# A change to a kernel

A Trainium2 kernel in Tile. Each change is traced through the code before it is run; then its result is given, and at the end why.

## The inputs

From the reference program:

~~~python
D_MODEL = 1024
BATCH = 1
SEQ = 512
DEPTH = 1
DEC_BATCH = 1
DEC_SEQ = 1024
PAST_LEN = 128
D_MIX = D_MODEL
D_ATTN = D_MIX // 2
D_POOL = D_MIX - D_ATTN
HEAD_DIM = 64
N_HEADS = D_ATTN // HEAD_DIM
N_KV_HEADS = 2
GROUP = N_HEADS // N_KV_HEADS
D_Q = N_HEADS * HEAD_DIM
D_KV = N_KV_HEADS * HEAD_DIM
POOL_WINDOWS = (2, 4, 8, 16)
N_POOL_GROUPS = len(POOL_WINDOWS)
POOL_GROUP_DIM = D_POOL // N_POOL_GROUPS
D_IN = D_Q + 2 * D_KV + D_POOL
D_FF = 4 * D_MODEL
GRID_W = 64
ROPE_THETA = 10000.0
Q_BLOCK = 128
EPS = 1e-6
N_MOD = 6
kernel_name = "hymba_attn_pool_encoder"
_first_inputs = setup_inputs
_drawn_inputs = setup_inputs
def setup_inputs(seed: int = 0) -> dict:
    key = jax.random.key(seed)
    ks = jax.random.split(key, 20)
    f32 = jnp.float32
    def nrm(k, shape, scale):
        return jax.random.normal(k, shape, f32) * scale
    def gain(k, shape):
        return 1.0 + 0.02 * jax.random.normal(k, shape, f32)
    return {
        "x_prompt": nrm(ks[0], (BATCH, SEQ, D_MODEL), 1.0),
        "x_sample": nrm(ks[1], (DEC_BATCH, DEC_SEQ, D_MODEL), 1.0),
        "c_prompt": nrm(ks[2], (BATCH, D_MODEL), 1.0),
        "c_sample": nrm(ks[3], (DEC_BATCH, D_MODEL), 1.0),
        "w_ada": nrm(ks[4], (DEPTH, D_MODEL, N_MOD * D_MODEL), 0.5 * D_MODEL ** -0.5),
        "b_ada": nrm(ks[5], (DEPTH, N_MOD * D_MODEL), 0.01),
        "g_pre_mix": gain(ks[6], (DEPTH, D_MODEL)),
        "g_post_mix": gain(ks[7], (DEPTH, D_MODEL)),
        "g_pre_mlp": gain(ks[8], (DEPTH, D_MODEL)),
        "g_post_mlp": gain(ks[9], (DEPTH, D_MODEL)),
        "w_in": nrm(ks[10], (DEPTH, D_MODEL, D_IN), D_MODEL ** -0.5),
        "g_q": gain(ks[11], (DEPTH, HEAD_DIM)),
        "g_k": gain(ks[12], (DEPTH, HEAD_DIM)),
        "w_pool": nrm(ks[13], (DEPTH, N_POOL_GROUPS, POOL_GROUP_DIM, POOL_GROUP_DIM), POOL_GROUP_DIM ** -0.5),
        "pool_scale": gain(ks[14], (DEPTH, D_POOL)),
        "w_out": nrm(ks[15], (DEPTH, D_MIX, D_MODEL), D_MIX ** -0.5),
        "w_ff1": nrm(ks[16], (DEPTH, D_MODEL, D_FF), D_MODEL ** -0.5),
        "w_ff2": nrm(ks[17], (DEPTH, D_FF, D_MODEL), D_FF ** -0.5),
    }
def setup_inputs(seed=0):
    import zlib
    import numpy as np
    out = dict(_first_inputs(seed))
    spreads = {}
    factors = {'b_ada': 3.901,
     'g_pre_mix': 8.0,
     'g_post_mix': 23.143,
     'g_pre_mlp': 98.729,
     'g_post_mlp': 105.773,
     'g_q': 118.64,
     'g_k': 121.396,
     'pool_scale': 68.161}
    for name, (base, spread) in spreads.items():
        noise = np.random.default_rng([zlib.crc32(name.encode()), seed]).standard_normal(out[name].shape)
        drawn = base * np.exp(spread * noise) if base else spread * noise
        out[name] = __import__('jax').numpy.asarray(drawn.astype(out[name].dtype))
    for name, factor in factors.items():
        out[name] = (out[name] * factor).astype(out[name].dtype)
    return out
def setup_inputs(seed=0):
    import zlib
    import numpy as np
    out = dict(_drawn_inputs(seed))
    spreads = {}
    factors = {'g_pre_mlp': 2.675, 'g_post_mlp': 2.771, 'g_q': 8.0, 'g_k': 8.0}
    for name, (base, spread) in spreads.items():
        noise = np.random.default_rng([zlib.crc32(name.encode()), seed]).standard_normal(out[name].shape)
        drawn = base * np.exp(spread * noise) if base else spread * noise
        out[name] = __import__('jax').numpy.asarray(drawn.astype(out[name].dtype))
    for name, factor in factors.items():
        out[name] = (out[name] * factor).astype(out[name].dtype)
    return out
~~~

## The kernel

This version passes the check below. Parts that the changes do not touch are left out, as marked.

~~~python
from contextlib import ExitStack
import concourse.bass as bass
import concourse.tile as tile
from concourse import mybir
from concourse._compat import with_exitstack
F32 = mybir.dt.float32
F32R = mybir.dt.float32r
I32 = mybir.dt.int32
BF16 = mybir.dt.bfloat16
AF = mybir.ActivationFunctionType
AL = mybir.AluOpType
AX = mybir.AxisListType
PSUM = bass.MemoryType.PSUM
KB = 8
NFB = 32
EPS = 1e-6
MAGIC = float(0x5F3759DF)
V_GPM, V_GQM, V_GPL, V_GQL, V_PS, V_B, V_C = 0, 8, 16, 24, 32, 36, 84
NV = 100
def weave(fg, bgs):
    credit = [0.0] * len(bgs)
    for _ in fg:
        for i, (bg, rate) in enumerate(bgs):
            credit[i] += rate
            while credit[i] >= 1.0:
                credit[i] -= 1.0
                next(bg, None)
def drain(g):
    for _ in g:
        pass
def chain(*gs):
    for g in gs:
        yield from g
@with_exitstack
def hymba_encoder_layer(ctx, tc, xp, xs, ns_, vec, gqk, rope, edge, ident_in, w_ada_c,
                        w_in_k, w_in, w_pool, w_out, w_ff1, w_ff2, yp, ys):
    nc = tc.nc
    T = {0: 512, 1: 1024}
    NH = {0: 1, 1: 2}
    X = {0: xp, 1: xs}
    Y = {0: yp, 1: ys}
    def open_pool(name, bufs=1, **kw):
        g = tc.tile_pool(name=name, bufs=bufs, reuse_waits="tile", **kw)
        p = g.__enter__()
        return p, (lambda: g.__exit__(None, None, None))
    def open_each(prefix, n, **kw):
        ps = [open_pool(f"{prefix}{i}", **kw) for i in range(n)]
        def close():
            for _, c in reversed(ps):
                c()
        return [p for p, _ in ps], close
    const = ctx.enter_context(tc.tile_pool(name="const", bufs=1))
    rpool = ctx.enter_context(tc.tile_pool(name="rpool", bufs=2))
    st_p = ctx.enter_context(tc.tile_pool(name="stats", bufs=2))
    dram = ctx.enter_context(tc.tile_pool(name="dram", bufs=1, space=bass.MemoryType.DRAM))
    ps_mm = ctx.enter_context(tc.tile_pool(name="ps_mm", bufs=2, space=PSUM))
    ps_m = ctx.enter_context(tc.tile_pool(name="ps_m", bufs=1, space=PSUM))
# ... lines 58 to 60 left out
    q_d = {c: dram.tile([4, 64, 2, 2, T[c]], F32, name=f"q_d{c}") for c in (0, 1)}
    a_d = {c: dram.tile([4, 2, 2, 64, T[c]], F32, name=f"a_d{c}") for c in (0, 1)}
    p_d = {c: dram.tile([4, 128, T[c]], F32, name=f"p_d{c}") for c in (0, 1)}
    u_d = dram.tile([4, 128, 1024], F32, name="u_d")
    f_d = dram.tile([7, 14, 128, 512], F32, name="f_d")
    fl_d = dram.tile([2, 4, 128, 512], F32, name="fl_d")
    s1_d = dram.tile([16, 128, 512], F32, name="s1_d")
    x1_d = {c: dram.tile([8, 128, T[c]], F32, name=f"x1_d{c}") for c in (0, 1)}
    dma = nc.sync.dma_start
    put = nc.scalar.dma_start
    vt = const.tile([128, NV], F32, name="vt")
    dma(vt, vec)
    ident = const.tile([128, 128], F32, name="ident")
    dma(ident, ident_in)
    ones = const.tile([128, 128], F32, name="ones")
    nc.vector.memset(ones, 1.0)
    mod = const.tile([128, 48, 2], F32, name="mod")
    a_mix = const.tile([128, KB, 2], F32, name="a_mix")
    a_mlp = const.tile([128, KB, 2], F32, name="a_mlp")
    gg_mix = const.tile([128, KB, 2], F32, name="gg_mix")
    gg_mlp = const.tile([128, KB, 2], F32, name="gg_mlp")
    edge_t = const.tile([128, 4, 2, 8], F32, name="edge_t")
    wp = const.tile([128, 4, 128], F32, name="wp")
    def bvec(off, n):
        return vt[:, off:off + n].unsqueeze(2).to_broadcast([128, n, 2])
    sc = const.tile([128, 2, KB], F32, name="sc")
# ... lines 87 to 91 left out
    def load_raw(src, n=1024):
        r = rpool.tile([128, 1024], F32, tag="raw", name="raw")
        dma(r[:, :n], src)
        return r
    wp_ = [None]
    def load_w(src, n=1024, dst=None):
        r = load_raw(src, n)
        if dst is None:
            fh, fl = (wp_[0].tile([128, 1024], F32R, tag=t, name=t)[:, :n] for t in ("wh", "wl"))
        else:
            fh, fl = dst()
        nc.scalar.activation(out=fh, in_=r[:, :n], func=AF.Copy)
        nc.vector.tensor_tensor(fl, r[:, :n], fh.bitcast(F32), AL.subtract)
        return tuple(f.rearrange("p (k m) -> p k m", m=128) for f in (fh, fl))
    w_seq = []
    w_ready = []
    AHEAD = 2
    def next_w():
        while w_seq and len(w_ready) < AHEAD + 1:
            w_ready.append(load_w(*w_seq.pop(0)))
        return w_ready.pop(0)
    def mm_tile():
        return ps_mm.tile([128, 512], F32, tag="mm", name="mm")
    def block(ps, wh, wl, acts, ks=range(KB)):
        for i, k in enumerate(ks):
            ah, al = acts[k]
            nc.tensor.matmul(ps, lhsT=wh[:, k, :], rhs=ah, start=(i == 0), stop=False)
            nc.tensor.matmul(ps, lhsT=wh[:, k, :], rhs=al, start=False, stop=False)
            nc.tensor.matmul(ps, lhsT=wl[:, k, :], rhs=ah, start=False, stop=(i == len(ks) - 1))
            if i % 2 or i == len(ks) - 1:
                yield
    def rsqrt_small(out, ms, shape, pool, tag):
        t = pool.tile(shape, F32, tag=tag + "t", name="rs_t")
        nc.vector.tensor_scalar(out.bitcast(I32), ms.bitcast(I32), -0.5, MAGIC, op0=AL.mult, op1=AL.add)
        for _ in range(3):
            nc.vector.tensor_tensor(t, out, out, AL.mult)
            nc.vector.scalar_tensor_tensor(t, t, -0.5, ms, op0=AL.mult, op1=AL.mult)
            nc.vector.scalar_tensor_tensor(out, t, 1.5, out, op0=AL.add, op1=AL.mult)
    def norm_bc(ms, n=4, keep=False):
        rs = st_p.tile([128, n], F32, tag="nv_rs", name="nv_rs")
        rsqrt_small(rs, ms, [128, n], st_p, "nv")
        r = ps_m.tile([128, n * 128], F32, tag="m", name="nv_r")
        for j in range(n):
            nc.tensor.matmul(r[:, j * 128:(j + 1) * 128], lhsT=rs[:, j:j + 1].to_broadcast([128, 128]),
                             rhs=ident, start=True, stop=True)
        if keep:
            return r
        rt = st_p.tile([128, n * 128], F32, tag="nv_R", name="nv_R")
        nc.scalar.activation(out=rt, in_=r, func=AF.Copy)
        return rt
    def square_sums(m, sq, first, last):
        n = m.shape[1]
        for j in range(n):
            nc.tensor.matmul(m[:, j:j + 1], lhsT=sq[:, j * 128:(j + 1) * 128], rhs=ones[:, 0:1],
                             start=first and j == 0, stop=last and j == n - 1)
    def sums_tile(n=4):
        return ps_m.tile([128, 512], F32, tag="m", name="nv_m")[:, 0:n]
    def norm_sums(m, keep=False):
        n = m.shape[1]
        ms = st_p.tile([128, n], F32, tag="nv_ms", name="nv_ms")
        nc.vector.tensor_scalar(ms, m, 1.0 / 1024.0, EPS, op0=AL.mult, op1=AL.add)
        return norm_bc(ms, n, keep)
    def norm_vec(sqs, keep=False):
        m = sums_tile(sqs[0].shape[1] // 128)
        for i, sq in enumerate(sqs):
            square_sums(m, sq, i == 0, i == len(sqs) - 1)
        return norm_sums(m, keep)
    def sumsq_add(ss, src, m, eng):
        sq = ss if m == 0 else st_p.tile([128, 512], F32, tag="sq", name="sq")[:, :src.shape[-1]]
        nc.scalar.activation(out=sq, in_=src, func=AF.Square)
        if 0 < m < KB - 1:
            eng.tensor_tensor(ss, ss, sq, AL.add)
        return sq
    def modulate(xt, R, a, sh, hh, hl, pin=False, eng=None):
        (eng or nc.vector).tensor_tensor(xt, xt, R, AL.mult)
        ins = nc.scalar.activation(out=xt, in_=xt, func=AF.Identity, bias=sh, scale=a)
        if pin:
            tc.keep_in_program_order(ins)
        nc.scalar.activation(out=hh, in_=xt, func=AF.Copy)
        nc.vector.tensor_tensor(hl, xt, hh.bitcast(F32), AL.subtract)
    def gemv_part(c, jb, r, cb, out):
        return nc.vector.tensor_tensor_reduce(out=out, in0=r, in1=cb, op0=AL.mult, op1=AL.add,
                                              scale=1.0, scalar=0.0, accum_out=mod[:, jb, c:c + 1])
    def mod_mix(c, k):
        mc = mod[:, k:k + 9:8, c]
        nc.vector.tensor_tensor(mc, mc, vt[:, V_B + k:V_B + k + 9:8], AL.add)
        nc.vector.scalar_tensor_tensor(a_mix[:, k, c:c + 1], mod[:, 8 + k, c:c + 1], 1.0,
                                       vt[:, V_GPM + k:V_GPM + k + 1], op0=AL.add, op1=AL.mult)
    def gemv_done(c, j0):
        mc = mod[:, j0:j0 + 8, c]
        nc.vector.tensor_tensor(mc, mc, vt[:, V_B + j0:V_B + j0 + 8], AL.add)
        if j0 == 16:
            nc.vector.tensor_tensor(gg_mix[:, :, c], mc, vt[:, V_GQM:V_GQM + 8], AL.mult)
        if j0 == 32:
            nc.vector.scalar_tensor_tensor(a_mlp[:, :, c], mc, 1.0, vt[:, V_GPL:V_GPL + 8],
                                           op0=AL.add, op1=AL.mult)
        if j0 == 40:
            nc.vector.tensor_tensor(gg_mlp[:, :, c], mc, vt[:, V_GQL:V_GQL + 8], AL.mult)
    def gemv_cols(c, cb, lo=16, hi=48, pool=None):
        late = []
        for jb in range(lo, hi):
# ... lines 193 to 197 left out
            else:
                r = pool.tile([128, 1024], F32, tag="g", name="g", bufs=2)
# ... lines 200 to 208 left out
    def make_cb(c, cb, pool=None, tag="m"):
        for hf in range(2):
            m = (pool or ps_m).tile([128, 512], F32, tag=tag, name="cbm")
            for k in range(4):
                kb = hf * 4 + k
                nc.tensor.matmul(m[:, k * 128:(k + 1) * 128],
                                 lhsT=sc[:, c, kb:kb + 1].to_broadcast([128, 128]), rhs=ident,
                                 start=True, stop=True)
            nc.scalar.activation(out=cb[:, hf * 512:(hf + 1) * 512], in_=m, func=AF.Copy)
    attc, attc_close = open_pool("attc", side="right")
    inp, inp_close = open_pool("inp", side="right")
    attp, attp_close = open_pool("attp", side="right")
    pq, pq_close = open_pool("pq", side="right")
    pd, pd_close = open_pool("pd", side="right")
    pc, pc_close = open_each("pc", 3, side="right")
    pa, pa_close = open_pool("pa")
    pb, pb_close = open_each("pb", KB)
    ac = {0: attp, 1: attc}
    vst = {c: ac[c].tile([128, T[c] // 128, 2, 2, 64], F32R, name=f"vst{c}") for c in (1, 0)}
    kst = {c: ac[c].tile([128, 2, T[c]], F32, name=f"kst{c}") for c in (1, 0)}
    cb0 = inp.tile([128, 1024], F32, name="cb0")
    tabs = inp.tile([128, 4, 8, 64], F32, name="tabs")
    def tmp(name, tag):
        return inp.tile([128, 512], F32, tag=tag, name=name, bufs=2)
    def setup_rest():
        dma(edge_t, edge)
        dma(wp.rearrange("p g d -> p (g d)"), w_pool)
        gt = tmp("gt", "y")
        dma(gt[:, 0:128], gqk.partition_broadcast(128))
        nc.vector.tensor_scalar(gt[:, 0:64], gt[:, 0:64], 0.125, None, op0=AL.mult)
        cst = tmp("cs", "t2")
        dma(cst, rope)
        cs = cst.rearrange("p (a b d) -> p a b d", a=2, b=8)
        def gb(lo):
            return gt[:, lo:lo + 32].unsqueeze(1).to_broadcast([128, 8, 32])
        yield
        for qk in range(2):
            o = 64 * qk
            nc.vector.tensor_tensor(tabs[:, 2 * qk, :, 0:32], cs[:, 0], gb(o), AL.mult)
            nc.vector.tensor_tensor(tabs[:, 2 * qk, :, 32:64], cs[:, 0], gb(o + 32), AL.mult)
            nc.vector.scalar_tensor_tensor(tabs[:, 2 * qk + 1, :, 0:32], cs[:, 1], -1.0, gb(o + 32),
                                           op0=AL.mult, op1=AL.mult)
            nc.vector.tensor_tensor(tabs[:, 2 * qk + 1, :, 32:64], cs[:, 1], gb(o), AL.mult)
            yield
    R_t = {}
    h_t = {}
    n_post = [0]
    s2 = ps_s.tile([128, 1024], F32, tag="s", name="s2")
    def pre_norm(hf):
        ms = st_p.tile([128, 4], F32, tag="pn_ms", name="pn_ms")
        for j in range(4):
            x = raw_tile()
            dma(x, ns_[hf * 4 + j])
            nc.scalar.activation(out=x, in_=x, func=AF.Square, accum_out=ms[:, j:j + 1])
            yield
        nc.vector.tensor_scalar(ms, ms, 1.0 / 1024.0, EPS, op0=AL.mult, op1=AL.add)
        R_t[1, hf] = norm_bc(ms)
        yield
    def raw_tile():
        return rpool.tile([128, 1024], F32, tag="raw", name="raw")
    def make_h(c, hf, pool):
        R = R_t[c, hf]
        xs2 = []
        def load():
            k = 2 * len(xs2)
            x2 = inp.tile([128, 1024], F32, tag="g", name="g", bufs=2) if hf and k < 4 else raw_tile()
            x2 = x2.rearrange("p (k t) -> p k t", k=2)
            dma(x2, X[c][k:k + 2, :, hf * 512:(hf + 1) * 512].rearrange("k p t -> p k t"))
            xs2.append(x2)
        if hf:
            load()
            load()
        for k in range(KB):
            if hf == 0:
                mod_mix(c, k)
            hh = pool[k].tile([128, 512], F32R, name=f"hh{hf}_{k}")
            hl = pool[k].tile([128, 512], F32R, name=f"hl{hf}_{k}")
            if k // 2 == len(xs2):
                load()
            x2 = xs2[k // 2]
            modulate(x2[:, k % 2], R, a_mix[:, k, c:c + 1], mod[:, k, c:c + 1], hh, hl,
                     eng=nc.vector)
            h_t[c, hf, k] = (hh, hl)
            yield
    def evac(ps, t=None):
        t = inp.tile([128, 528], F32, tag="pl", name="xT", bufs=3)[:, :512] if t is None else t
        nc.scalar.activation(out=t, in_=ps, func=AF.Copy)
        return t
    def natural(xT, pool=None, tag="t", out=None):
        t = (pool or ps_t).tile([128, 512], F32, tag=tag, name="nat") if out is None else out
        for j in range(4):
            nc.tensor.transpose(t[:, j * 128:(j + 1) * 128], xT[:, j * 128:(j + 1) * 128], ident)
        return t
    def qk_post(c, hf, xT, blk):
        is_q = blk < 4
        n_post[0] += 1
        t = natural(xT, ps_m, "m") if n_post[0] % 2 else natural(xT, out=s2[:, 512:1024])
        yield
        sq = st_p.tile([128, 512], F32, tag="sq", name="sqh")
        nc.scalar.activation(out=sq, in_=t, func=AF.Square)
        ms = st_p.tile([128, 8], F32, tag="qms", name="qms")
        nc.vector.tensor_reduce(ms, sq.rearrange("p (g d) -> p g d", d=64), AX.X, AL.add)
        nc.vector.tensor_scalar(ms, ms, 1.0 / 64.0, EPS, op0=AL.mult, op1=AL.add)
        rs = st_p.tile([128, 8], F32, tag="qrs", name="qrs")
        rsqrt_small(rs, ms, [128, 8], st_p, "q")
        yield
        y = tmp("y", "y")
        nc.vector.tensor_tensor(y.rearrange("p (g d) -> p g d", d=64), t.rearrange("p (g d) -> p g d", d=64),
                                rs.unsqueeze(2).to_broadcast([128, 8, 64]), AL.mult)
        b0 = hf * 4
        tC = tabs[:, 0 if is_q else 2, b0:b0 + 4, :].unsqueeze(2).to_broadcast([128, 4, 2, 64])
        tS = tabs[:, 1 if is_q else 3, b0:b0 + 4, :].unsqueeze(2).to_broadcast([128, 4, 2, 64])
        t2 = tmp("t2", "t2")
        y4, b4 = (z.rearrange("p (j h d) -> p j h d", j=4, h=2) for z in (y, t2))
        nc.vector.tensor_tensor(b4[:, :, :, 0:32], y4[:, :, :, 32:64], tS[:, :, :, 0:32], AL.mult)
        nc.vector.tensor_tensor(b4[:, :, :, 32:64], y4[:, :, :, 0:32], tS[:, :, :, 32:64], AL.mult)
        nc.vector.tensor_tensor(y4, y4, tC, AL.mult)
        nc.vector.tensor_tensor(y, y, t2, AL.add)
        yield
        tt = natural(y)
        hl = inp.tile([128, 2, 512], F32R, tag="rh", name="rh", bufs=2)
        nc.scalar.activation(out=hl[:, 0], in_=tt, func=AF.Copy)
        nc.vector.tensor_tensor(hl[:, 1], tt, hl[:, 0].bitcast(F32), AL.subtract)
        sl = slice(hf * 512, (hf + 1) * 512)
        if is_q:
            for h in range(2):
                put(q_d[c][blk, :, h, :, sl], hl[h * 64:h * 64 + 64].bitcast(F32))
        else:
            for p in range(2):
                for h in range(2):
                    put(kst[c][p * 64:p * 64 + 64, h, sl], hl[h * 64:h * 64 + 64, p].bitcast(F32))
        yield
    def v_post(c, hf, xT):
        t = natural(xT)
        tv = t.rearrange("p (j h d) -> p j h d", j=4, h=2)
        vh = vst[c][:, hf * 4:hf * 4 + 4, :, 0, :]
        vl = vst[c][:, hf * 4:hf * 4 + 4, :, 1, :]
        nc.scalar.activation(out=vh, in_=tv, func=AF.Copy)
        nc.vector.tensor_tensor(vl, tv, vh.bitcast(F32), AL.subtract)
        yield
    u_t = {}
    def u_evac(ps, g):
        u = pq.tile([128, 8 + 512 + 8], F32, name=f"up{g}")
        nc.gpsimd.memset(u[:, 0:8], 0.0)
        nc.gpsimd.memset(u[:, 520:528], 0.0)
        u_t[g] = u
        nc.scalar.activation(out=u[:, 8:520], in_=ps, func=AF.Copy)
    def u_load(g, f, u):
        lo, hi = (8, 528) if f == 0 else (0, 520)
        e = 0 if f == 0 else 520
        nc.gpsimd.memset(u[:, e:e + 8], 0.0)
        dma(u[:, lo:hi], u_d[g, :, f * 512 + lo - 8:f * 512 + hi - 8])
    def u_post(c, g, buf=None):
        w = 2 << g
        hw = w // 2
        for f in range(NH[c]):
            if c:
                u, nx = buf
                u_load(g, f, u)
                yield
            else:
                u = u_t[g]
                nx = inp.tile([128, 528], F32, tag="pl", name="pl", bufs=3)
            cur, off, width, step = u, 8 - hw, 512 + w - 1, 1
            for lv in range(g + 1):
                width -= step
                nc.vector.tensor_tensor(nx[:, :width], cur[:, off:off + width],
                                        cur[:, off + step:off + step + width], AL.add)
                cur, off = nx, 0
                step *= 2
                yield
            mx = u[:, 8:520]
            ends = []
            if f == 0:
                ends.append((0, hw, 0))
            if f == NH[c] - 1 and hw > 1:
                ends.append((513 - hw, 512, 1))
            for lo, hi, e in ends:
                nc.vector.tensor_tensor(cur[:, lo:hi], cur[:, lo:hi], edge_t[:, g, e, 0:hi - lo], AL.mult)
            nc.vector.scalar_tensor_tensor(mx, cur[:, :512], 1.0 / w, mx, op0=AL.mult, op1=AL.subtract)
            yield
            pp = ps_t.tile([128, 512], F32, tag="t", name="pp")
            nc.tensor.matmul(pp, lhsT=wp[:, g, :], rhs=mx, start=True, stop=True)
            nc.scalar.activation(out=mx, in_=pp, func=AF.Copy, scale=vt[:, V_PS + g:V_PS + g + 1])
            put(p_d[c][g, :, f * 512:f * 512 + 512], mx)
            yield
    STRIPES = (4, 5, 0, 1, 2, 3, 6, 7, 8, 9)
    def in_proj_p():
        make_cb(0, cb0, ps_t, "t")
        make_cb(1, cb1, ps_t, "t")
        pss = [mm_tile() for _ in range(2)]
        pss += [ps_t.tile([128, 512], F32, tag="t", name="tb") for _ in range(2)]
        pss += [s2[:, 0:512], s2[:, 512:1024], ps_x.tile([128, 512], F32, tag="x", name="xb")]
        hp = []
        ss = st_p.tile([128, 512], F32, tag="ss", name="ss")
        for k in range(KB):
            t = pd.tile([128, 512], F32, name=f"hp{k}")
            dma(t, xp[k])
            hp.append(t)
        for k in range(KB):
            if k == 0:
                nc.scalar.activation(out=ss, in_=hp[k], func=AF.Square)
            else:
                sq = st_p.tile([128, 512], F32, tag="sq", name="sq")
                nc.scalar.activation(out=sq, in_=hp[k], func=AF.Square)
                nc.vector.tensor_tensor(ss, ss, sq, AL.add)
        R = norm_vec([ss])
        late = []
        def sample_part(lag):
            while len(late) > lag:
                jb, r = late.pop(0)
                tc.keep_in_program_order(gemv_part(1, jb, r, cb1, r))
        for k in range(KB):
            for jb in (k, 8 + k):
                r = pa.tile([128, 1024], F32, tag="ga", name="ga", bufs=7)
                dma(r, w_ada_c[jb])
                junk = inp.tile([128, 528], F32, tag="pl", name="junk", bufs=3)[:, :512].bitcast(BF16)
                ins = gemv_part(0, jb, r, cb0, junk)
                if k:
                    tc.keep_in_program_order(ins)
                late.append((jb, r))
            w = pb[k].tile([128, 7, 128], F32, name=f"pw{k}")
            dma(w.rearrange("p b m -> p (b m)"), w_in_k[k])
            mod_mix(0, k)
            nc.vector.tensor_tensor(hp[k], hp[k], R, AL.mult)
            nc.scalar.activation(out=hp[k], in_=hp[k], func=AF.Identity, bias=mod[:, k, 0:1], scale=a_mix[:, k, 0:1])
            sample_part(4)
            for i in range(7):
                nc.tensor.matmul(pss[i], lhsT=w[:, i, :], rhs=hp[k], start=(k == 0), stop=(k == KB - 1))
                yield
        xs_ = {}
        for i in (2, 3, 0, 4, 5, 1):
            xs_[STRIPES[i]] = evac(pss[i], pq.tile([128, 512], F32, name=f"xp{i}"))
        u_evac(pss[6], 0)
        sample_part(0)
        yield
        posts.append(qk_post(0, 0, xs_[4], 4))
        posts.append(qk_post(0, 0, xs_[0], 0))
        posts.append(v_post(0, 0, xs_[5]))
        posts.append(u_post(0, 0))
        rp = run_posts()
        for g in range(1, 4):
            w = pc[3 - g].tile([128, 8, 128], F32, name=f"pu{g}")
            dma(w, w_in[6 + g].rearrange("p k m -> p (k m)"))
            ps = mm_tile()
            for k in range(KB):
                nc.tensor.matmul(ps, lhsT=w[:, k, :], rhs=hp[k], start=(k == 0), stop=(k == KB - 1))
                if k % 2:
                    next(rp, None)
                yield
            u_evac(ps, g)
            posts.append(u_post(0, g))
        for b in (1, 2, 3):
            posts.append(qk_post(0, 0, xs_[b], b))
        rest.append(rp)
    S_IN = (4, 5, 9, 0, 8, 1, 7, 2, 6, 3)
    def in_proj_s():
        pend = []
        ws = {}
        for blk, hf in [(b, f) for f in range(2) for b in S_IN[:3]] + [(b, f) for b in S_IN[3:] for f in range(2)]:
            if hf == 0:
                ws[blk] = next_w()
            wh, wl = ws[blk]
            ps = mm_tile()
            for _ in block(ps, wh, wl, [h_t[1, hf, k] for k in range(KB)]):
                if pend and next(pend[0], 1) == 1:
                    pend.pop(0)
                yield
            if blk < 5:
                pend.append(qk_post(1, hf, evac(ps), blk))
            elif blk == 5:
                pend.append(v_post(1, hf, evac(ps)))
            else:
                put(u_d[blk - 6, :, hf * 512:(hf + 1) * 512], evac(ps))
        while pend:
            if next(pend[0], 1) == 1:
                pend.pop(0)
            yield
    def attention(c, pool):
        n = T[c]
        nkb = n // 128
        ns = n // 512
        units = [(qb, j) for j in range(4) for qb in range(nkb)]
        state = {}
        def qk(u, h):
            qb, j = units[u]
            kv = j // 2
            if h == 0:
                qc = 1
                if qb % qc == 0:
                    q2 = pool.tile([128, 2, 2, qc * 128], F32, tag="q", name="q", bufs=2)
                    for dup in range(2):
                        dma(q2[dup * 64:dup * 64 + 64],
                                            q_d[c][j, :, :, :, qb * 128:(qb + qc) * 128])
                    state["q"] = q2
                q = state["q"][:, :, :, qb % qc * 128:qb % qc * 128 + 128].bitcast(F32R)
                ph = pool.tile([128, nkb, 2, 128], F32R, tag="ph", name="ph", bufs=2)
                pl = pool.tile([128, nkb, 2, 128], F32R, tag="pl", name="pl", bufs=2)
                state[u] = {"q": q, "ph": ph, "pl": pl}
            q = state[u]["q"]
            s = ps_s.tile([128, 1024], F32, tag="s", name="s") if c else s2
            for f in range(ns):
                for p in range(2):
                    nc.tensor.matmul(s[:, f * 512:(f + 1) * 512], lhsT=q[:, h, p, :],
                                     rhs=kst[c][:, kv, f * 512:(f + 1) * 512].bitcast(F32R),
                                     start=(p == 0), stop=(p == 1))
            mx = st_p.tile([128, 1], F32, tag="amx", name="amx", bufs=3)
            den = st_p.tile([128, 1], F32, tag="aden", name="aden", bufs=3)
            nc.vector.tensor_reduce(mx, s[:, :n], AX.X, AL.max, negate=True)
            pr = pool.tile([128, n], F32, tag="p", name="p", bufs=3)
            nc.scalar.activation(out=pr, in_=s[:, :n], func=AF.Exp, bias=mx, accum_out=den)
            nc.vector.reciprocal(den, den)
            if h == 0:
                nc.scalar.activation(out=pr, in_=pr, func=AF.Copy, scale=den)
            else:
                nc.vector.tensor_scalar(pr, pr, den, None, op0=AL.mult)
            state[u][h] = pr
        def tr(u, h, f):
            pr = state[u][h]
            t = ps_t.tile([128, 4, 128], F32, tag="t", name="pT")
            for k in range(4):
                nc.tensor.transpose(t[:, k, :], pr[:, (4 * f + k) * 128:(4 * f + k + 1) * 128], ident)
            hi = state[u]["ph"][:, 4 * f:4 * f + 4, h, :]
            lo = state[u]["pl"][:, 4 * f:4 * f + 4, h, :]
            nc.scalar.activation(out=hi, in_=t, func=AF.Copy)
            nc.vector.tensor_tensor(lo, t, hi.bitcast(F32), AL.subtract)
        def pv(u):
            qb, j = units[u]
            kv = j // 2
            st = state.pop(u)
            x = ps_x.tile([128, 2, 128], F32, tag="x", name="x")
            for k in range(nkb):
                v = vst[c][:, k, kv].rearrange("p a d -> p (a d)")
                nc.tensor.matmul(x, lhsT=v, rhs=st["ph"][:, k], start=(k == 0), stop=False)
                nc.tensor.matmul(x, lhsT=v, rhs=st["pl"][:, k], start=False, stop=(k == nkb - 1))
                if k % 4 == 3:
                    yield
            ao = pool.tile([128, 2, 128], F32, tag="ao", name="ao", bufs=2)
            nc.scalar.activation(out=ao, in_=x, func=AF.Copy)
            put(a_d[c][j].rearrange("h p d t -> (p d) h t")[:, :, qb * 128:(qb + 1) * 128], ao)
        nu = len(units)
        for i in range(2 * nu + 3):
            if i < 2 * nu:
                qk(i // 2, i % 2)
                yield
            if 1 <= i <= 2 * nu:
                for f in range(ns):
                    tr((i - 1) // 2, (i - 1) % 2, f)
                    yield
            if i >= 3 and i % 2 == 1:
                yield from pv((i - 3) // 2)
    ss_t = {}
    acc = {}
    hb = {}
    ring = [[], 0]
    land_ = [None, 0]
    def land():
        return land_[0].tile([128, 512], F32, tag="x", name="x", bufs=land_[1])
    def pair():
        pools, n = ring
        ring[1] += 1
        n %= sum(b for _, b in pools)
        for i, (pool, b) in enumerate(pools):
            if n < b:
                return tuple(pool.tile([128, 512], F32R, tag=f"f{t}{i}", name=f"f{t}", bufs=b) for t in "hl")
            n -= b
    def hi_lo(c, hf):
        return [(t[:, 0], t[:, 1]) for t in hb[c, hf]]
    acts_ = {}
    def out_prep(c, hf, pool, n, lands=None):
        sl = slice(hf * 512, (hf + 1) * 512)
        acts = acts_[c, hf] = {}
        def landing():
            return lands.pop(0) if lands else pool.tile([128, 512], F32, tag="l", name="l", bufs=4)
        for k in (4, 5, 6, 7, 0, 1, 2, 3):
            r = landing()
            if k < 4:
                r2 = landing()
                for p, z in enumerate((r, r2)):
                    for h in range(2):
                        dma(z[h * 64:h * 64 + 64], a_d[c][k, h, p, :, sl])
                nc.vector.tensor_tensor(r, r, r2, AL.add)
            else:
                dma(r, p_d[c][k - 4, :, sl])
            hh, hl = (pool.tile([128, 512], F32R, tag=f"o{t}", name=f"o{t}", bufs=n) for t in "hl")
            nc.scalar.activation(out=hh, in_=r, func=AF.Copy)
            nc.vector.tensor_tensor(hl, r, hh.bitcast(F32), AL.subtract)
            acts[k] = (hh, hl)
            yield
    def out_proj(c, hf):
        acts = acts_.pop((c, hf))
        yield
        ss = st_p.tile([128, 512], F32, tag="ss", name="ss")
        for m in range(KB):
            wh, wl = next_w()
            ps = mm_tile()
            yield from block(ps, wh, wl, acts, ks=(4, 5, 6, 7, 0, 1, 2, 3))
            nc.scalar.activation(out=acc[c, hf][m], in_=ps, func=AF.Copy)
            sq = sumsq_add(ss, acc[c, hf][m], m, nc.vector)
        ss_t[c, hf] = ss, sq
    def out_post(c, hf):
        sl = slice(hf * 512, (hf + 1) * 512)
        R = norm_vec(ss_t[c, hf])
        yield
        sqs = []
        if c == 0:
            sums = sums_tile()
        else:
            ss = st_p.tile([128, 512], F32, tag="ss", name="ss2")
        for m in range(KB):
            mx = acc[c, hf][m]
            xt = land()
            dma(xt, X[c][m, :, sl])
            nc.vector.scalar_tensor_tensor(mx, mx, gg_mix[:, m, c:c + 1], R, op0=AL.mult, op1=AL.mult)
            nc.vector.tensor_tensor(mx, mx, xt, AL.add)
            put(x1_d[c][m, :, sl], mx)
            if c == 0:
                nc.scalar.activation(out=xt, in_=mx, func=AF.Square)
                sqs.append(xt)
                if m > 1:
                    square_sums(sums, sqs[m - 2], m == 2, False)
            else:
                sq = sumsq_add(ss, mx, m, nc.vector)
            yield
        if c == 0:
            for m in (KB - 2, KB - 1):
                square_sums(sums, sqs[m], False, m == KB - 1)
            R2 = norm_sums(sums)
        else:
            R2 = norm_vec([ss, sq])
        yield
        if c == 1 and hf == 1:
            yield from combine_h(R2)
            return
        for m, (hh, hl) in enumerate(hi_lo(c, hf)):
            modulate(acc[c, hf][m], R2, a_mlp[:, m, c:c + 1], mod[:, 24 + m, c:c + 1], hh, hl)
            yield
    def ffn_ops(groups):
        ops = []
        g0 = done = 0
        for gi, G in enumerate(groups):
            first, last = gi == 0, gi == len(groups) - 1
            while done < min(g0 + G + 1, NFB):
                ops.append(((w_ff1[done],), done, None))
                done += 1
            for m in range(KB):
                ops.append(((w_ff2[m, :, g0:g0 + G, :], G * 128), None, (m, g0, G, first, last)))
            g0 += G
        return ops
    def sumsq_last(c, hf, m, t0, n, fin):
        a = acc[c, hf][m][:, t0:t0 + n]
        if m == 0 and t0 == 0:
            ss_t[c, hf] = st_p.tile([128, 512], F32, tag="ss", name="ssf")
        ss = ss_t[c, hf][:, t0:t0 + n]
        sq = sumsq_add(ss, a, m, nc.vector)
        if m == KB - 1:
            fin((c, hf, [ss, sq], t0, n))
    def ffn(c, ops, fin):
        f_t = {}
# ... lines 668 to 690 left out
    SGROUPS = ((0, 5), (10, 5), (20, 4))
    LAST0 = 28
    PAIRS = [(g0 + i, g0 + G + i) for g0, G in SGROUPS for i in range(G)] + [(28, 30), (29, 31)]
    NE = 12
    hop = {}
    stage_ = [None]
    def stage():
        return stage_[0].tile([128, 512], F32, tag="x", name="x", bufs=12)
    def prod(ps, w, b, start=True):
        wh, wl = w
        n = len(b)
        for k, (bh, bl) in enumerate(b):
            for i, (x, y) in enumerate(((wh, bh), (wh, bl), (wl, bh))):
                nc.tensor.matmul(ps, lhsT=x[:, k, :], rhs=y, start=start and k == i == 0,
                                 stop=k == n - 1 and i == 2, skip_group_check=not start)
            if k % 2 or k == n - 1:
                yield
    def split(hi, lo, x):
        nc.scalar.activation(out=hi, in_=x, func=AF.Copy)
        nc.vector.tensor_tensor(lo, x, hi.bitcast(F32), AL.subtract)
    made = set()
    def combine_h(R2):
        a0, a1 = acc[1, 0], acc[1, 1]
        def put_op(p, k, x):
            t = hop[p][k]
            split(t[:, 0], t[:, 1], x)
# ... lines 717 to 745 left out
        for k in range(4):
            hop[P4].append(eb[k].tile([128, 2, 512], F32R, tag="a", name="hT"))
# ... lines 748 to 750 left out
    def hops(p):
        return [(t[:, 0], t[:, 1]) for t in hop[p]]
    def w_pair(x, n=1024):
        h, l = (wp_[0].tile([128, 1024], F32R, tag=t, name=t)[:, :n] for t in ("wh", "wl"))
        split(h, l, x)
        return tuple(f.rearrange("p (k m) -> p k m", m=128) for f in (h, l))
    def w_two(x):
        w = w_pair(x)
        return [tuple(f[:, 4 * i:4 * i + 4] for f in w) for i in range(2)]
    def ff1_s(need, ahead):
        seq = [(e, True, False) for e in range(NE)] + [(i, False, i < NE) for i in range(len(PAIRS))]
        n_raw = [0]
        def raw(i, q, early):
            if early:
                t = raw_tile()
            else:
                r = n_raw[0] % 6
                n_raw[0] += 1
                t = raw_tile() if r < 2 else ed[r - 2].tile([128, 1024], F32, tag="a", name="rawx")
            dma(t, w_ff1[PAIRS[i][q]])
            return t
        raws = []
        def load_raws(upto):
            while len(raws) <= min(upto, len(seq) - 1):
                i, early, late = seq[len(raws)]
                raws.append([raw(i, q, early) for q in range(1 if early else 2)])
# ... lines 777 to 802 left out
        for n in range(len(order) - 1):
            if order[n][1] == P4 and order[n + 1][1] in (P1, P5):
                order[n], order[n + 1] = order[n + 1], order[n]
        order[-5:] = [order[n] for n in (-4, -5, -2, -3, -1)]
        count = [0]
        def prepare(upto):
            while gens and count[0] < upto:
                i, g = gens[0]
                got = next(g, None)
                if got is None:
                    gens.pop(0)
                    continue
                ready[i, got[0]] = got[1]
                count[0] += 1
        bank = {}
        s = {}
        f = {}
        def square(x, src):
            nc.scalar.activation(out=x, in_=src, func=AF.Relu)
            nc.scalar.activation(out=x, in_=x, func=AF.Square)
        for n, (i, p, early, late) in enumerate(order):
# ... lines 824 to 829 left out
            if p == P1 or (p == P6 and late):
                bank[i, "a"] = ps_f.tile([128, 512], F32, tag="a", name="pa", bufs=3)
            if p == P5:
                bank[i, "c"] = ps_f.tile([128, 512], F32, tag="c", name="pc", bufs=2)
                if late:
                    s["l", i] = stage()
                    dma(s["l", i], s1_d[i])
            if p == P7 and late:
                f[i, 0] = stage()
                dma(f[i, 0], f_d[P1, i])
            ps = mm_tile() if p == P2 else bank[i, "c" if p in (P5, P3) else "a"]
            yield from prod(ps, w, hops(p), p in (P1, P2, P5) or (p == P6 and late))
            if p == P1:
                s[1] = stage()
# ... lines 844 to 872 left out
            if i >= 14:
                for q, x in enumerate(f.pop((i, q), None) for q in range(4)):
                    if x is not None:
                        put(fl_d[i - 14, q], x)
            elif p == P4:
                ff2_factors(i, *(f.pop((i, q)) for q in range(4)))
    def ff2_factors(i, f11, f12, f21, f22):
        dma(f_d[P2, i], f21)
        dma(f_d[P3, i], f22)
        t1, t2, t4 = stage(), stage(), stage()
        nc.vector.tensor_tensor(t1, f12, f11, AL.subtract)
        dma(f_d[P5, i], t1)
        nc.vector.tensor_tensor(f12, f22, f12, AL.subtract)
        dma(f_d[P7, i], f12)
        nc.vector.tensor_tensor(t2, f22, t1, AL.subtract)
        dma(f_d[P6, i], t2)
        nc.vector.tensor_tensor(t4, f21, t2, AL.subtract)
        dma(f_d[P4, i], t4)
    f_ring = []
    f_n = [0]
    def f_tile():
        f_n[0] += 1
        return f_ring[(f_n[0] - 1) % len(f_ring)].tile([128, 2, 512], F32R, tag="a", name="fo")
    def ff2_s(pools):
# ... lines 897 to 905 left out
        def load_f(q):
            n = loaded[0]
            if n >= len(owner) or (n + 1 >= 12 and owner[n + 1 - 12] >= q):
                return False
            loaded[0] += 2
            r = raw_tile()
# ... lines 912 to 920 left out
            for h in range(2):
                t = f_tile()
                split(t[:, 0], t[:, 1], r[:, h * 512:h * 512 + 512])
                fo.setdefault(keys[h], []).append((t[:, 0], t[:, 1]))
            return True
        def load_a(g, j, which):
            if g == len(SGROUPS):
                return
            g0, G = SGROUPS[g]
            m, pool, d = (2 * j, pools["wra"], ra) if which == "a" else (2 * j + 1, pools["wrb"], rb)
            t = pool[j].tile([128, 1280], F32, tag="a", name=f"wr{which}{j}")[:, :2 * G * 128]
            dma(t.rearrange("p (k m) -> p k m", m=128), w_ff2[m, :, g0:g0 + 2 * G, :])
            d[g, j] = t
        def sums(g, j):
            n = SGROUPS[g][1] * 128
            a11, a12, a21, a22 = ra[g, j][:, :n], ra[g, j][:, n:], rb[g, j][:, :n], rb[g, j][:, n:]
            s1 = pools["wrx"][j].tile([128, 640], F32, tag="a", name=f"wx{j}")[:, :n]
            rx[g, j] = s1
            nc.vector.tensor_tensor(s1, a21, a22, AL.add)
            nc.vector.tensor_tensor(a21, a11, a21, AL.subtract)
            nc.vector.tensor_tensor(a11, s1, a11, AL.subtract)
            nc.vector.tensor_tensor(a12, a12, a11, AL.subtract)
        def prepare(upto):
            while todo and len(ready) < upto:
                g, p, j = todo.pop(0)
                g0, G = SGROUPS[g]
                n = G * 128
                if (g, p) == (0, P1) and j < 2:
                    src = raw_tile()[:, :n]
                    dma(src.rearrange("p (k m) -> p k m", m=128), w_ff2[2 * j, :, g0:g0 + G, :])
                else:
                    src = rx[g, j] if p == P5 else (rb if p in (P7, P4) else ra)[g, j]
                    src = src if p == P5 else src[:, n:] if p in (P2, P3, P4) else src[:, :n]
                ready[g, p, j] = w_pair(src, n)
        def load_k(m, pool):
            r = load_raw(w_ff2[m, :, LAST0:NFB, :], 512)[:, :512]
            t = pool.tile([128, 2, 512], F32R, name=f"wk{m}")
            split(t[:, 0], t[:, 1], r)
            wk[m] = tuple(t[:, q].rearrange("p (k m) -> p k m", m=128) for q in range(2))
# ... lines 960 to 969 left out
        Q = [[pools["accp"].tile([128, 512], F32, name=f"q{m}_{j}") for j in range(4)] for m in range(4)]
# ... lines 971 to 974 left out
        for g, p, j in steps:
# ... lines 976 to 981 left out
            if p == P1:
                load_a(g, j, "b")
            if lastg and p == P4 and j:
                load_k(j - 1, pools["kp0"])
            prepare(3)
            load_f(q)
            if p == P1:
                chain_[j] = ps_g.tile([128, 512], F32, tag=f"a{j}", name="pa")
# ... lines 990 to 992 left out
            for c in {P1: (c11,), P2: (c11,), P5: (c12, c22), P6: (c12,), P3: (c12,), P7: (c22,), P4: (c21,)}[p]:
                if g == 0 and p in (P1, P5, P4):
                    nc.scalar.activation(out=c[j], in_=ps, func=AF.Copy)
                else:
# ... lines 997 to 1004 left out
        for hf, t0, n in ((0, 0, 512), (1, 0, 256), (1, 256, 256)):
            for m in range(KB):
                if hf == 0 and 3 <= m + 2 < KB:
                    load_k(m + 2, pools["kp"])
                b = banks % 6
                banks += 1
                ps = (mm_tile() if b < 2 else ps_g.tile([128, 512], F32, tag=f"a{b - 2}", name="pb"))[:, :n]
                yield from prod(ps, wk[m], [tuple(x[:, t0:t0 + n] for x in fo["last", hf, k][0]) for k in range(4)])
                a = acc[1, hf][m][:, t0:t0 + n]
                nc.vector.tensor_tensor(a, a, ps, AL.add)
                sumsq_last(1, hf, m, t0, n, pools["fin"])
    def finish(c, hf, sqs, t0=0, n=512, lands=4):
        sl = slice(hf * 512 + t0, hf * 512 + t0 + n)
        g = 512 // n
        steps = range(0, KB, g)
        xts = {}
        def load(m):
            xts[m] = land()
            dma(xts[m].rearrange("p (m t) -> p m t", m=g), x1_d[c][m:m + g, :, sl].rearrange("m p t -> p m t"))
        for m in steps[:lands]:
            load(m)
        R = norm_vec(sqs, True)
        yield
        for m in steps:
            if m not in xts:
                load(m)
            for i in range(g):
                a = acc[c, hf][m + i][:, t0:t0 + n]
                xt = xts[m][:, i * n:i * n + n]
                out = a if g == 1 else xt
                gg = gg_mlp[:, m + i, c:c + 1]
                nc.vector.scalar_tensor_tensor(a, a, gg, R, op0=AL.mult, op1=AL.mult)
                (nc.gpsimd if c and m + i in (0, 2, 4) else nc.vector).tensor_tensor(out, a, xt, AL.add)
                yield
                yield
            dma(Y[c][m:m + g, :, sl].rearrange("m p t -> p m t"),
                (a if g == 1 else xts[m]).rearrange("p (m t) -> p m t", m=g))
    posts = []
    rest = []
    def run_posts():
        while posts:
            for _ in posts.pop(0):
                yield
    cb1 = pa.tile([128, 1024], F32, name="cb1")
# ... lines 1049 to 1054 left out
    wpool = ctx.enter_context(tc.tile_pool(name="wpool", bufs=3, reuse_waits="tile"))
# ... lines 1056 to 1063 left out
    def first_w(n):
        for _ in range(n):
            w_ready.append(load_w(*w_seq.pop(0)))
            yield
# ... lines 1068 to 1083 left out
    def hb_tiles(pools, name):
        return [p.tile([128, 2, 512], F32R, tag="a", name=f"{name}{i}") for i, p in enumerate(pools)]
    def acc_tiles(pools, name):
        ts = [p.tile([128, 2, 512], F32, tag="a", name=f"{name}{i}") for i, p in enumerate(pools)]
        return [ts[m % 4][:, m // 4] for m in range(KB)]
# ... lines 1089 to 1102 left out
    cb = f0.tile([128, 1056], F32, name="cb")
    def gemv_rest():
        make_cb(0, cb[:, 0:1024])
        yield from gemv_cols(0, cb[:, 0:1024], 40)
        make_cb(1, cb[:, 0:1024])
        yield from gemv_cols(1, cb[:, 0:1024])
        for g in range(4):
            yield from u_post(1, g, (cb[:, 0:528], cb[:, 528:1056]))
# ... lines 1111 to 1114 left out
    def after_attention():
        yield from bg
        yield from gv
        att1_close()
        attc_close()
        fa, fa_close = open_pool("fa", side="right")
        right[:] = fa, fa_close
        yield from out_prep(1, 0, fa, 14)
# ... lines 1123 to 1145 left out
    for n, p in enumerate((P5, P6, P3, P7)):
        hop[p] = [et[4 * n + k].tile([128, 2, 512], F32R, name=f"h{p}_{k}") for k in range(4)]
    hop[P4] = []
    op = out_post(1, 1)
    def need(p):
        while p not in made and p not in (P1, P2):
            next(op)
        if p == P4:
            drain(op)
# ... lines 1155 to 1157 left out
    def ahead():
        next(f2_)
# ... lines 1160 to 1164 left out
    ps_g = ctx.enter_context(tc.tile_pool(name="ps_g", bufs=1, space=PSUM, reuse_waits="tile"))
# ... lines 1166 to 1174 left out
    def close_w():
        for z in (wrb_close, wrx_close):
            z()
        pools["kp"], c = open_pool("kp")
        f2, c2 = open_pool("f2")
        last_close.extend((c2, c))
        land_[:] = f2, 8
    pools.update(accp=accp, kp0=kp0, wrx=wrx, wra=wra, wrb=wrb, close=close_w,
                 fin=lambda a: fin.append(finish(*a, lands=8)))
    for _ in chain(f2_, [0]):
        if fin and next(fin[0], 1) == 1:
            fin.pop(0)
    for f in fin:
# ... lines 1188 to 1190 left out
_ORDER = ["xp", "xs", "ns_", "vec", "gqk", "rope", "edge", "ident", "w_ada_c", "w_in_k", "w_in", "w_pool",
# ... lines 1192 to 1194 left out
    def a(name):
        return np.asarray(i[name])
    def cols(v):
        return v.reshape(-1, 128).T
    def xt(v):
        return v[0].T.reshape(8, 128, -1)
    def stat(w):
        k, m = w.shape
        return w.reshape(k // 128, 128, m // 128, 128).transpose(2, 1, 0, 3)
# ... lines 1204 to 1232 left out
def kernel(**inputs):
# ... lines 1234 to 1236 left out
    arrs = _layout(inputs)
    nc = bacc.Bacc("TRN2", target_bir_lowering=False, num_devices=1)
    feed, args = {}, []
    for n in _ORDER:
        feed[f"in_{n}"] = arrs[n]
        args.append(nc.dram_tensor(f"in_{n}", arrs[n].shape, mybir.dt.from_np(arrs[n].dtype), kind="ExternalInput").ap())
    for n, t in (("yp", 512), ("ys", 1024)):
        args.append(nc.dram_tensor(f"out_{n}", (8, 128, t), F32, kind="ExternalOutput").ap())
# ... lines 1245 to 1251 left out
~~~

## The check

Each version is built for the chip and then run in the instruction-level simulator with its race detector on. The run must end, and the outputs must be finite and agree with the reference within bounds. A version can fail by a data race, a semaphore race, a deadlock, NaN or inf, wrong values, a read of memory that it has not written, or a refusal by the build. The simulator fills memory that was never written with NaN and refuses most reads of bytes that still belong to an earlier tile. Tile gives a tile its slot at its first write; tiles of one tag take their slots in the order in which the code first writes them, while other ready work may be reordered; a deadlock over slots is found when the kernel is built. The race detector takes semaphore waits and drains, with what follows from them, as order. Queue order serves between TensorE's matmuls and transposes, except in the row-tile case below; on another engine it does not order a compute instruction's write after an earlier compute instruction's read, whatever the distance. It also counts as data races, when nothing orders them, two engines on one PSUM bank and 32-partition quadrant, reads included; two matmuls from different row tiles of one tiling mode into one bank and quadrant; and two Pool instructions in which different Q7 cores both read or both write the same 16 partitions, the cores being counted from each operand's start partition. A wait on an engine's compute instruction covers its earlier compute instructions. Most reads of SBUF or PSUM bytes last written under another tensor's name are refused, padding included.

## Change 1, to the kernel above

~~~diff
--- before.py
+++ after.py
@@ -336,7 +336,11 @@
         else:
             for p in range(2):
                 for h in range(2):
-                    put(kst[c][p * 64:p * 64 + 64, h, sl], hl[h * 64:h * 64 + 64, p].bitcast(F32))
+                    n = min(T[c] // 2, 512)
+                    for i in range(512 // n):
+                        t0 = hf * 512 + i * n
+                        r = (p + t0 // (T[c] // 2)) % 2 * 64
+                        put(kst[c][r:r + 64, h, t0:t0 + n], hl[h * 64:h * 64 + 64, p, i * n:i * n + n].bitcast(F32))
         yield
     def v_post(c, hf, xT):
         t = natural(xT)
@@ -507,11 +511,14 @@
                 state[u] = {"q": q, "ph": ph, "pl": pl}
             q = state[u]["q"]
             s = ps_s.tile([128, 1024], F32, tag="s", name="s") if c else s2
+            half = n // 2
             for f in range(ns):
-                for p in range(2):
-                    nc.tensor.matmul(s[:, f * 512:(f + 1) * 512], lhsT=q[:, h, p, :],
-                                     rhs=kst[c][:, kv, f * 512:(f + 1) * 512].bitcast(F32R),
-                                     start=(p == 0), stop=(p == 1))
+                nc.tensor.matmul(s[:, f * 512:(f + 1) * 512], lhsT=q[:, h, 0, :],
+                                 rhs=kst[c][:, kv, f * 512:(f + 1) * 512].bitcast(F32R), start=True, stop=False)
+            for f in range(2):
+                r = slice(f * 64, f * 64 + 64)
+                nc.tensor.matmul(s[:, f * half:(f + 1) * half], lhsT=q[r, h, 1, :],
+                                 rhs=kst[c][r, kv, f * half:(f + 1) * half].bitcast(F32R), start=False, stop=True)
             mx = st_p.tile([128, 1], F32, tag="amx", name="amx", bufs=3)
             den = st_p.tile([128, 1], F32, tag="aden", name="aden", bufs=3)
             nc.vector.tensor_reduce(mx, s[:, :n], AX.X, AL.max, negate=True)
~~~

### Trace

1. Hunks.
- Hunk 1 (`qk_post`, K branch): the `put` into `kst[c]` is split by token half. The partition block `r` holding part `p` (hi or lo) flips with the half.
- Hunk 2 (`attention.qk`): the `p` loop goes. It is replaced by `ns` full-K matmuls with `q[:, h, 0, :]`, `start=True, stop=False`, then two K=64 matmuls with `q[r, h, 1, :]` and `kst[c][r, kv, ...]`, `start=False, stop=True`, into `s[:, f*half:(f+1)*half]`. `s` is `s2` for c=0 and a `ps_s` tile of tag "s" for c=1.

2. Hunk 1 indices.
- c=0: `T=512`, `n = min(256, 512) = 256`, `i` in 0..1, `hf=0`. For i=0, `t0=0` and `r = p*64`. For i=1, `t0=256` and `r = (p+1)%2*64`.
- So tokens 0:256 hold hi on partitions 0:64 and lo on 64:128. Tokens 256:512 hold lo on 0:64 and hi on 64:128.
- c=1: `n=512`, one trip, `t0 = hf*512`, `r = (p+hf)%2*64`. Half 0 has hi on 0:64 and half 1 has hi on 64:128.
- Source slices `hl[h*64:h*64+64, p, i*n:i*n+n]` end at column 512 at most, inside `[128, 2, 512]`. Destination columns end at `T[c]`.

3. Is every byte of `kst` still written before it is read? For each `h` and each token half, p=0 and p=1 give r=0 and r=64 in some order. All 128 partitions × 2 heads × `T[c]` columns are written exactly once under the name `kst{c}`. The destinations are disjoint, so the extra DMAs (8 in place of 4 for c=0) have no write pair to order. They are plain copies from the ScalarE queue, F32 on both sides by `.bitcast(F32)`, with no cast. Coverage is complete.

4. The local `n` in `qk_post` is not used elsewhere in that function; `n_post` is a different name. In `qk`, `n` is the enclosing `T[c]`, so `half` is 256 for c=0 and 512 for c=1. The new `r` in `qk` shadows nothing used later in that function.

5. Values of the first matmul. `q2` is loaded twice, `dma(q2[dup * 64:dup * 64 + 64], q_d[c][j, ...])`, so partitions 0:64 and 64:128 hold the same q. With `lhsT=q[:, h, 0, :]` the contraction over 128 partitions gives q_hi·(block0 + block1) = q_hi·(k_hi + k_lo). The sum does not depend on which block holds hi, so the swap leaves this term unchanged.

6. Values of the second pair. For f=0, rows 0:64 and the first half of the columns hold k_hi by step 2. For f=1, rows 64:128 and the second half also hold k_hi. Each adds q_lo·k_hi. The dropped term is q_lo·k_lo, the same term `block` omits with its three products, second order in the split error. The large `g_q` and `g_k` factors make the scores very large, so this could matter at near ties in the softmax. The size cannot be fixed from the printed lines. It could show only at the end, in the comparison.

7. Operand legality of the K=64 matmuls. `lhsT` and `rhs` both start at partition 0 for f=0 and both at 64 for f=1, and both are float32r views. The Trainium skill page "TensorE: Matmul & The Clock Gate" states that the row tile position follows the start partition of `lhsT` and `rhs`, at 0/32/64/96. So f=0 is row tile 0 and f=1 is row tile 64 of one 64-row tiling. The outputs cover 128 partitions and 256 or 512 columns, each within one bank. The operands meet the stated rules.

8. Accumulation bits.
- c=1: `s[:, 0:512]` and `s[:, 512:1024]` are two banks of 512 fp32. Each gets its own `start=True` matmul, which clears that bank's bits and sets all 512 columns. The K=64 matmul then adds over the same columns.
- c=0: `ns=1`, one start matmul over `s2[:, 0:512]`, then adds on 0:256 and 256:512, all with bits set. The numbers are right if the writes do not collide.
- In c=0 two matmuls carry `stop=True` within one started region. On the chip the last flag changes nothing. Whether the group check objects to a `start=False` matmul after a `stop=True` on neighbouring columns is not shown; `prod` passes a `skip_group_check` argument to `nc.tensor.matmul`, so such a check exists. The verdict does not rest on it.

9. Banks of the two row tiles, c=1. f=0 writes `s[:, 0:512]` from row tile 0, and f=1 writes `s[:, 512:1024]` from row tile 64. The tile is 4 KiB per partition, two banks, and the two writes fall in different ones. For the next `qk` call, two full-K matmuls come first on the TensorE queue, and the earlier readers `tensor_reduce` and `Exp` of the slot must finish before the rewrite. The sample sequence has no conflict of this kind.

10. Banks of the two row tiles, c=0. f=0 writes `s2[:, 0:256]`, bytes 0 to 1023 of each partition. f=1 writes `s2[:, 256:512]`, bytes 1024 to 2047. Both lie in the first 2 KiB bank of `s2`, on all four quadrants, since the output has 128 partitions. Is anything between them? They are traced back to back in `for f in range(2):`, with no instruction or `yield` between. Both depend on the start matmul ahead of them, and f=1 reads nothing that f=0 writes. Tile gives two TensorE instructions queue order only, and it does not add a semaphore for row tiles sharing a bank inside one tile.

11. Does queue order suffice? The Trainium skill page "PSUM — Partial Sum Buffer" states that different row tiles cannot access one bank at the same time, that software must synchronise them, and that such writes raise the collision error even though matmuls issue in order. Disjoint columns do not help, as the unit is bank × quadrant. The check counts exactly this pair as a data race. It occurs at the first call, `qk(0, 0)` of `attention(0, ...)`, and again in each of the 32 calls (16 units × 2 heads), on every schedule.

12. Readers of `s`. `tensor_reduce(mx, s[:, :n], ...)` and the `Exp` activation read the tile after its writers by Tile's dependencies, and a wait on the last matmul covers the earlier ones. No tile, tag or pool is added, so slots and space are unchanged. The driver lines that call `attention` are left out.

13. Weighing. Coverage, indices and accumulation bits hold, and the sample path uses separate banks. The prompt path puts row tiles 0 and 64 into one bank of `s2` with only queue order between them (steps 10 and 11), which is certain on every schedule. An objection by the group check (step 8) is possible but not shown. A value error (step 6) would come later. The forecast is a data race, a PSUM bank conflict, at the first prompt score block.

Verdict before the run: it fails with a data race (chance of passing: 6 in 100).

### Result

The version failed with a data race.

~~~text
PsumBankConflict: PSUM bank conflict (core 0): PE WRITE(s2_168) and the earlier PE WRITE(s2_168) both use PSUM bank 3, partitions 0-31, and nothing orders them: the earlier instruction is PE instruction #215 and engine PE is only synchronized with PE instructions through #201. PSUM collision: two Tensor Engine matmuls from different row tiles (stationary operands at SBUF partitions 0 and 64, tiling mode 64x128) write the same PSUM bank quadrant (partitions 0-127 and 0-127) without ordering. The PE array runs different row tiles of one tiling mode concurrently; on trn2 this is NRT error 1004 (PSUM_COLLISION) at 4 or more fp32 columns per matmul and silently wrong sums at 1-2 columns.
Prior Instruction I-1124 :  PE Matmult out=[dt.float32@s2_168_set:[[1024, 128], [1, 256]]] in=[dt.float32r@kst0_165_set:[[1024, 64], [1, 256]], dt.float32r@q_1118_set+128:[[512, 64], [1, 128]]] start_tensor_calc=False stop_tensor_calc=True tile_size=(64, 128) tile_position=(0, 0) 
Current Instruction I-1125 :  PE Matmult out=[dt.float32@s2_168_set+256:[[1024, 128], [1, 256]]] in=[dt.float32r@kst0_165_set+65792:[[1024, 64], [1, 256]], dt.float32r@q_1118_set+32896:[[512, 64], [1, 128]]] start_tensor_calc=False stop_tensor_calc=True tile_size=(64, 128) tile_position=(64, 0)  update:S[PE_49]+=2
~~~

## Trying a fix

Steps 10 and 11 found it: I-1124 (`f=0`, stationary partition 0) and I-1125 (`f=1`, partition 64) both write `s2`, bank 3, with no order between them. A repair must keep one row tile per bank; splitting by 512-token bank instead of `T[c] // 2` supplies that.

~~~diff
--- before.py
+++ after.py
@@ -337,9 +337,6 @@
             for p in range(2):
                 for h in range(2):
-                    n = min(T[c] // 2, 512)
-                    for i in range(512 // n):
-                        t0 = hf * 512 + i * n
-                        r = (p + t0 // (T[c] // 2)) % 2 * 64
-                        put(kst[c][r:r + 64, h, t0:t0 + n], hl[h * 64:h * 64 + 64, p, i * n:i * n + n].bitcast(F32))
+                    r = (p + hf) % 2 * 64
+                    put(kst[c][r:r + 64, h, sl], hl[h * 64:h * 64 + 64, p].bitcast(F32))
         yield
     def v_post(c, hf, xT):
@@ -512,12 +509,11 @@
             q = state[u]["q"]
             s = ps_s.tile([128, 1024], F32, tag="s", name="s") if c else s2
-            half = n // 2
             for f in range(ns):
                 nc.tensor.matmul(s[:, f * 512:(f + 1) * 512], lhsT=q[:, h, 0, :],
                                  rhs=kst[c][:, kv, f * 512:(f + 1) * 512].bitcast(F32R), start=True, stop=False)
-            for f in range(2):
+            for f in range(ns):
                 r = slice(f * 64, f * 64 + 64)
-                nc.tensor.matmul(s[:, f * half:(f + 1) * half], lhsT=q[r, h, 1, :],
-                                 rhs=kst[c][r, kv, f * half:(f + 1) * half].bitcast(F32R), start=False, stop=True)
+                nc.tensor.matmul(s[:, f * 512:(f + 1) * 512], lhsT=q[r, h, 1, :],
+                                 rhs=kst[c][r, kv, f * 512:(f + 1) * 512].bitcast(F32R), start=False, stop=True)
             mx = st_p.tile([128, 1], F32, tag="amx", name="amx", bufs=3)
             den = st_p.tile([128, 1], F32, tag="aden", name="aden", bufs=3)
~~~

The prompt now has one K=64 matmul over all 512 columns, from row tile 0, with k_hi on partitions 0:64. The sample keeps row tiles 0 and 64 in separate banks, with the layout unchanged. Each bank holds one start and one stop, which also removes the doubt of step 8. No tile or slot is added. The remaining risk is the dropped q_lo·k_lo term with its very large scores, and a fault hidden behind the first; both look modest. Chance of passing: 85 in 100.

The patched version passed the check.

The run confirms that one K=64 matmul from row tile 0 over the prompt's 512 columns raises no bank conflict and that the values stay within bounds; it was not run on a chip. This cures the fault. It gives up the prompt's pair of row tiles, and it still drops the q_lo·k_lo product for both sequences, as the change did. The cause's "A repair must keep one row tile per bank" is too strong: real order between the two writes would also serve.

## Why change 1 failed

The rule comes from the message and from the Trainium skill page "PSUM — Partial Sum Buffer", which agree: different row tiles of one tiling mode must not write one bank quadrant unsynchronised, whatever the columns. The original kernel was protected because both matmuls of a prompt score block into `s2` contracted over all 128 partitions.

A chip would be harmed: message and page give error 1004 at 4 or more fp32 columns, and here there are 256 (not run on a chip).

The trace in hindsight. Steps 10 and 11 decided it, and both hold. Step 8's doubt is not settled: the build accepted two `stop=True` matmuls, since the run reached them, but the race ended the run at the second of them. Step 6's doubt is settled for both sequences on the check's inputs: the patched version drops the lo-by-lo product in each and meets the bounds. The pass also supports step 9's separate banks in the simulator. Step 11's placing at the first call leaned on the left-out driver lines; the message names `kst0` but not the call.

To carry over. When a change splits a matmul into row tiles (operands starting at different partitions, here 0 and 64), compute the output byte range of each for every sequence length and check that no two share a 2 KiB PSUM bank quadrant with only queue order between them.
